# A change to a kernel

A Trainium2 kernel in raw Bass. Each change is traced through the code before it is run; then its result is given, and at the end why.

## The inputs

From the reference program:

~~~python
D_MODEL = 1024
BATCH = 1
SEQ = 512
DEPTH = 2
N_MIXERS = 2
N_HEADS = 16
HEAD_DIM = D_MODEL // N_HEADS
ATTN_WIDTH = N_HEADS * HEAD_DIM
Q_BLOCK = 128
CONV_WIDTH = D_MODEL
CONV_TAPS = 3
PLE_DIM = 256
N_ATTN_LAYERS = (DEPTH + 1) // 2
N_CONV_LAYERS = DEPTH // 2
ATTN_IN_COLS = 4 * ATTN_WIDTH + N_HEADS
CONV_IN_COLS = 4 * CONV_WIDTH
RMS_EPS = 1e-6
kernel_name = "fox_shortconv_interleaved_hybrid"
_drawn_inputs = setup_inputs
def setup_inputs(seed: int = 0) -> dict:
    key = jax.random.key(seed)
    ks = jax.random.split(key, 16)
    f32 = jnp.float32
    d = D_MODEL
    x = jax.random.normal(ks[0], (BATCH, SEQ, d), f32)
    p = jax.random.normal(ks[1], (DEPTH, BATCH, SEQ, PLE_DIM), f32)
    attn_w_in = jax.random.normal(ks[2], (N_ATTN_LAYERS, d, ATTN_IN_COLS), f32) * d ** -0.5
    attn_b_f = jax.random.uniform(ks[3], (N_ATTN_LAYERS, N_HEADS), f32, 1.0, 4.0)
    attn_w_out = jax.random.normal(ks[4], (N_ATTN_LAYERS, ATTN_WIDTH, d), f32) * ATTN_WIDTH ** -0.5
    conv_w_in = jax.random.normal(ks[5], (N_CONV_LAYERS, d, CONV_IN_COLS), f32) * d ** -0.5
    conv_kernel = jax.random.normal(ks[6], (N_CONV_LAYERS, CONV_TAPS, CONV_WIDTH), f32) * CONV_TAPS ** -0.5
    conv_w_out = jax.random.normal(ks[7], (N_CONV_LAYERS, CONV_WIDTH, d), f32) * CONV_WIDTH ** -0.5
    norm_pre = 1.0 + 0.05 * jax.random.normal(ks[8], (DEPTH, d), f32)
    norm_post = 1.0 + 0.05 * jax.random.normal(ks[9], (DEPTH, d), f32)
    pe_norm = 1.0 + 0.05 * jax.random.normal(ks[10], (DEPTH, d), f32)
    pe_w_gate = jax.random.normal(ks[11], (DEPTH, d, d), f32) * d ** -0.5
    pe_w_proj = jax.random.normal(ks[12], (DEPTH, PLE_DIM, d), f32) * PLE_DIM ** -0.5
    return {"x": x, "p": p,
            "attn_w_in": attn_w_in, "attn_b_f": attn_b_f, "attn_w_out": attn_w_out,
            "conv_w_in": conv_w_in, "conv_kernel": conv_kernel, "conv_w_out": conv_w_out,
            "norm_pre": norm_pre, "norm_post": norm_post,
            "pe_norm": pe_norm, "pe_w_gate": pe_w_gate, "pe_w_proj": pe_w_proj}
def setup_inputs(seed=0):
    import zlib
    import numpy as np
    out = dict(_drawn_inputs(seed))
    spreads = {}
    factors = {'pe_norm': 5.23}
    for name, (base, spread) in spreads.items():
        noise = np.random.default_rng([zlib.crc32(name.encode()), seed]).standard_normal(out[name].shape)
        drawn = base * np.exp(spread * noise) if base else spread * noise
        out[name] = __import__('jax').numpy.asarray(drawn.astype(out[name].dtype))
    for name, factor in factors.items():
        out[name] = (out[name] * factor).astype(out[name].dtype)
    return out
~~~

## The kernel

This version passes the check below. Parts that the changes do not touch are left out, as marked.

~~~python
from contextlib import ExitStack
import numpy as np
import concourse.bass as bass
from concourse import mybir
F32 = mybir.dt.float32
F32R = mybir.dt.float32r
ALU = mybir.AluOpType
ACT = mybir.ActivationFunctionType
P = 128
SEQ = 512
D = 1024
KT = D // P
TT = SEQ // P
HEADS = 16
DH = D // HEADS
PAIRS = HEADS // 2
PLE = 256
PLE_KT = PLE // P
TAPS = 3
EPS = 1e-6
MASKED = -1e30
RING = 4
RAW = 2
LOGIT_BUFS = 4
PT_STEP = (TT - 1) * P
PLE_STEPS = KT // 2
WIDE = 2
STEP_QKVZ = 0
TAIL_STEPS = 2 * (KT - 1) + PLE_STEPS
STEP_OUT = [STEP_QKVZ + 4 * PAIRS, STEP_QKVZ + 4 * PAIRS + TAIL_STEPS + 4 * KT]
STEP_PLE = [s + KT - 1 for s in STEP_OUT]
STEP_GATE = [s + PLE_STEPS for s in STEP_PLE]
STEP_CONV = STEP_OUT[0] + TAIL_STEPS
SLOT_QKVZ = 0
SLOT_OUT = [SLOT_QKVZ + 4 * PAIRS, SLOT_QKVZ + 4 * PAIRS + 6 * KT]
SLOT_GATE = [s + KT for s in SLOT_OUT]
SLOT_CONV = SLOT_GATE[0] + KT
SLOTS = SLOT_GATE[1] + KT
PLE_AFTER = [6, 8]
F_PART = 32
TR_BANKS = 3
POOL_TILES = [1, 4]
USE_V = 0
USE_T = -8
ACT_H = [0, 3 * KT]
ACT_U = [KT, 4 * KT]
ACT_G = [2 * KT, 5 * KT]
SCORE_AT = {0: 0, 1: 1, 2: 2, 3: 3, 6: 4, 7: 5, 8: 6, 9: 7}
TRANSPOSE_AT = {3: 0, 4: 1, 5: 2, 6: 3, 9: 4, 10: 5, 11: 6, 12: 7}
PV_AT = {8: 0, 13: 1}
SUM_AT = {9: 0, 14: 1}
WEIGHTS_AT = 2
V_AT = 14
GROUPS = 16
P_AT = 4
NORM_AFTER = KT - 2
BEHIND = 3
def wait(eng, sem, count):
    if not isinstance(count, int) or count > 0:
        eng.wait_ge(sem, count)
def stream(slot):
    return slot + sum(slot > s + after for s in SLOT_OUT for after in PLE_AFTER)
def ple_stream(l, k):
    return stream(SLOT_OUT[l] + PLE_AFTER[k]) + 1
def tile_step(first, m):
    return first + m - (m > WIDE)
def trunk(nc, xT_in, pT_in, weights, f_in, b_f_in, pre_in, post_in, pe_in, taps_in, outT):
    negc_dram = nc.dram_tensor("negc_scratch", [HEADS, SEQ], F32).ap()
    ctx = ExitStack()
    with ctx:
        def sb(name, shape, dt=F32, at=ctx):
            return at.enter_context(nc.sbuf_tensor(name, shape, dt))
        def sem(name):
            return ctx.enter_context(nc.semaphore(name))
        xT = sb("xT", [P, KT, SEQ])
# ... lines 76 to 83 left out
        mean_w = sb("mean_w", [P, P], F32R)
        g_pre = sb("g_pre", [P, 2, KT])
# ... lines 86 to 88 left out
        rs = sb("rs", [P, SEQ])
# ... lines 90 to 103 left out
        f_raw = sb("f_raw", [P, KT, F_PART], at=f_part)
# ... lines 105 to 129 left out
        t_a = [sb(f"t_a{i}", [P, SEQ], at=late) for i in range(2)]
        t_b = [sb(f"t_b{i}", [P, SEQ], at=late) for i in range(2)]
# ... lines 132 to 148 left out
        ps_pj = [ctx.enter_context(nc.psum_tensor(f"ps_pj{i}", [P, SEQ], F32)) for i in range(2)]
        ps_sc = [ctx.enter_context(nc.psum_tensor(f"ps_sc{i}", [P, SEQ], F32)) for i in range(2)]
        ps_tr = [ctx.enter_context(nc.psum_tensor(f"ps_tr{i}", [P, SEQ], F32)) for i in range(TR_BANKS)]
        ps_o = ctx.enter_context(nc.psum_tensor("ps_o", [P, SEQ], F32))
# ... lines 153 to 155 left out
        f_loaded = sem("f_loaded")
        g_loaded = [sem(f"g_loaded{i}") for i in range(5)]
# ... lines 158 to 161 left out
        pj_done = sem("pj_done")
        pj_free = [sem(f"pj_free{i}") for i in range(2)]
# ... lines 164 to 171 left out
        mean_ready = sem("mean_ready")
# ... lines 173 to 175 left out
        act_ready = sem("act_ready")
# ... lines 177 to 211 left out
        g_scaled = sem("g_scaled")
        x_new = sem("x_new")
        y_scaled = sem("y_scaled")
        v_self = sem("v_self")
        g_tanh = sem("g_tanh")
# ... lines 217 to 219 left out
        stored = sem("stored")
        block = ctx.enter_context(nc.Block())
        def count(c, per, m0, jj):
            return c + per * m0 + 2 * per * jj
        def halved(c, per, m0, jj):
            return (c + per * m0) // 2 + per * jj
        def tr_uses(c, m0, jj):
            return c // TR_BANKS + 9 // TR_BANKS * (m0 + 2 * jj)
        def last_step(slot):
            for l in range(2):
                for first_slot, first in ((SLOT_OUT[l], STEP_OUT[l]), (SLOT_GATE[l], STEP_GATE[l])):
                    m = slot - first_slot
                    if 0 <= m < KT:
                        return tile_step(first, m - (m == WIDE))
            return slot + (TAIL_STEPS - 2 * KT) * (slot >= SLOT_CONV)
        def causal(pt, i):
            part = pt[:, i * P:i * P + PT_STEP * (i + 1)]
            return part.rearrange("p (k c) -> p k c", c=PT_STEP)[:, :, 0:P]
        @block.sync
        def _(sp):
            def load_slot(slot, place):
                wait(sp, w_ready, slot - RAW + 1)
                src = weights[bass.ds(slot, 1), :, :].rearrange("o p (k c) -> p (o k) c", c=P)
                sp.dma_start(w_raw[place % RAW][:], src).then_inc(w_loaded[place % RAW], 16)
            def load_bias(a, h):
                wait(sp, logit_ready, 8 * a - 8 + 4 * h + 4)
                for i in range(TT):
                    n = (i + 1) * P
                    row = negc_dram[bass.ds(2 * a + h, 1), 0:n]
                    sp.dma_start(bias[h][:, i, 0:n], row.to_broadcast([P, n])).then_inc(bias_loaded[h], 16)
            sp.dma_start(g_pre[:], pre_in).then_inc(g_loaded[0], 16)
            sp.dma_start(f_raw[:], f_in).then_inc(f_loaded, 16)
            for k in range(KT):
                sp.dma_start(xT[:, k, :], xT_in[k]).then_inc(x_loaded[k], 16)
                if k == 1 or k == 3:
                    load_slot(k // 2, k // 2)
            sp.dma_start(b_f[:], b_f_in).then_inc(g_loaded[1], 16)
            for slot in range(2, 6):
                load_slot(slot, slot)
            sp.dma_start(g_post[:], post_in).then_inc(g_loaded[2], 16)
            sp.dma_start(g_pe[:], pe_in).then_inc(g_loaded[3], 16)
            sp.dma_start(taps[:], taps_in).then_inc(g_loaded[4], 16)
            sp.wait_ge(f_chain, 3)
            sp.dma_start(negc_dram, f_negc[:]).then_inc(negc_stored, 16)
            sp.wait_ge(negc_stored, 16)
            def turn(m):
                load_bias(m, 0)
                load_slot(6 + 4 * m, 6)
                load_slot(7 + 4 * m, 7)
                load_bias(m, 1)
                load_slot(8 + 4 * m, 8)
                load_slot(9 + 4 * m, 9)
            turn(0)
            with sp.Fori(1, PAIRS) as m:
                turn(m)
            after = stream(SLOT_CONV) + RAW
            for slot in range(6 + 4 * PAIRS, after):
                load_slot(slot, slot)
                if slot == 7 + 4 * PAIRS:
                    sp.wait_ge(act_ready, ACT_U[0] + KT)
                    sp.dma_start(p_in[:], pT_in[0]).then_inc(p_loaded, 16)
            with sp.Fori(0, KT) as m:
                for j in range(4):
                    load_slot(4 * m + after + j, after + j)
            sp.wait_ge(p_ready, 1)
            sp.dma_start(p_in[:], pT_in[1]).then_inc(p_loaded, 16)
            for slot in range(after + 4 * KT, stream(SLOTS)):
                load_slot(slot, slot)
            for m in range(KT):
                sp.wait_ge(x_new, 3 * KT + m + 1)
                sp.dma_start(outT[m], xT[:, m, :]).then_inc(stored, 16)
            sp.wait_ge(stored, 16 * KT)
        @block.gpsimd
        def _(pool):
            nc.gpsimd.memset(ident[:], 0.0).then_inc(consts, 1)
            pool.wait_ge(consts, 1)
            nc.gpsimd.affine_select(out=ident[:], in_=ident[:], compare_op=ALU.not_equal, fill=1.0, base=0,
                                    pattern=[[-1, P]], channel_multiplier=1).then_inc(consts, 1)
            nc.gpsimd.memset(mean_f[:], 1.0 / D).then_inc(consts, 1)
            nc.gpsimd.memset(future[:], 0.0).then_inc(consts, 1)
            pool.wait_ge(consts, 4)
            nc.gpsimd.affine_select(out=future[:], in_=future[:], compare_op=ALU.is_ge, fill=MASKED, base=0,
                                    pattern=[[-1, P]], channel_multiplier=1).then_inc(consts, 1)
            pool.wait_ge(consts, 5)
            def weight_lo(slot, place):
                pool.wait_ge(w_hi_done, slot + stream(place) - place + 1)
                if place in [slot + 3 for slot in SLOT_GATE]:
                    pool.wait_ge(w_ready, stream(place))
                nc.gpsimd.tensor_tensor(w_lo[place % RING][:], w_raw[stream(place) % RAW][:], w_hi[place % RING][:],
                                        ALU.subtract).then_inc(w_ready, 1)
            def mask(a, h):
                pool.wait_ge(bias_loaded[h], 64 * a + 64)
                for i in range(TT):
                    diagonal = bias[h][:, i, i * P:(i + 1) * P]
                    nc.gpsimd.tensor_tensor(diagonal, diagonal, future[:], ALU.add).then_inc(bias_ready[h], 1)
            def turn(m):
                weight_lo(3 + 4 * m, 3)
                weight_lo(4 + 4 * m, 4)
                mask(m, 0)
                weight_lo(5 + 4 * m, 5)
                weight_lo(6 + 4 * m, 6)
                mask(m, 1)
            pool.wait_ge(f_hi_done, 1)
            nc.gpsimd.tensor_tensor(f_w[:, :, F_PART:2 * F_PART], f_raw[:], f_w[:, :, 0:F_PART], ALU.subtract
                                    ).then_inc(f_ready, 1)
            for slot in range(3):
                weight_lo(slot, slot)
            with pool.Fori(0, PAIRS) as m:
                turn(m)
            weight_lo(SLOT_OUT[0] + 3, SLOT_OUT[0] + 3)
            def add_square(n):
                if n % KT > 0:
                    pool.wait_ge(sq_ready, n - n // KT)
                    pool.wait_ge(acc_done, n)
                    nc.gpsimd.tensor_tensor(acc[:], acc[:], sq[n % 2][:], ALU.add).then_inc(acc_done, 1)
            for l in range(2):
                pool.wait_ge(rs_ready, 3 * l + 2)
                for m in range(KT):
                    for i, tile in enumerate(POOL_TILES):
                        if m == 2 * i:
                            nc.gpsimd.tensor_tensor(t_b[i][:], yT[:, tile, :], rs[:], ALU.mult).then_inc(y_scaled, 1)
                    add_square(3 * KT * l + KT + m)
                    if m == 4:
                        weight_lo(SLOT_GATE[l] + 3, SLOT_GATE[l] + 3)
                for m in range(KT):
                    for slot in ([4, 5] if m == 0 else [m + 5]):
                        if slot < KT + 3 * (l == 0):
                            weight_lo(SLOT_GATE[l] + slot, SLOT_GATE[l] + slot)
                if l == 0:
                    with pool.Fori(0, KT) as m:
                        for j in range(4):
                            weight_lo(4 * m + SLOT_CONV + 3 + j, SLOT_CONV + 3 + j)
        @block.scalar
        def _(act):
            def weight_hi(slot, place):
                position = stream(place)
                act.wait_ge(w_loaded[position % RAW], 16 * (position // RAW + 1) + (16 // RAW) * (slot - place))
                if place >= RING:
                    act.wait_ge(pj_done, last_step(place - RING) + 1 + (slot - place))
                nc.scalar.copy(w_hi[place % RING][:], w_raw[position % RAW][:]).then_inc(w_hi_done, 1)
            def ple_weight_hi(l, k):
                position = ple_stream(l, k)
                act.wait_ge(w_loaded[position % RAW], 16 * (position // RAW + 1))
                nc.scalar.copy(w_ple_hi[:, k], w_raw[position % RAW][:].rearrange("p k c -> p (k c)")
                               ).then_inc(w_hi_done, 1)
# ... lines 365 to 375 left out
            def norm_sum(n):
                if n == 0:
                    act.wait_ge(x_acc, KT)
                else:
                    act.wait_ge(acc_done, KT * n)
                wait(act, st_done, n)
                nc.scalar.copy(acc_hi[:], acc[:]).then_inc(acc_hi_done, 1)
            def norm_root(n):
                act.wait_ge(st_done, n + 1)
                nc.scalar.activation(root[:], ps_o[:, 0:2 * TT:2], ACT.Sqrt, bias=EPS).then_inc(root_done, 1)
            def norm_spread(n):
                act.wait_ge(spread_done, n + 1)
                nc.scalar.copy(rs[:], ps_o[:]).then_inc(rs_ready, 1)
# ... lines 389 to 412 left out
            def turn(m0, jj, project, attend):
                m = m0 + 2 * jj
                b = m0 % 2
                s = STEP_QKVZ + 4 * m0
                for g in range(GROUPS):
                    if attend and g in TRANSPOSE_AT:
                        pt_round(TRANSPOSE_AT[g], m0, jj)
                    if attend and g in SCORE_AT:
                        score_exp(SCORE_AT[g], m0, jj)
                    if g == 1 and attend:
                        act.wait_ge(pj_free[(s - 1) % 2], halved(STEP_QKVZ - 1, 4, m0, jj) + 1)
                        nc.scalar.activation(z_tanh[:], scaled[1][:], ACT.Tanh, scale=0.5
                                             ).then_inc(z_tanh_done, 1)
                    if g in (4, 5) and project:
                        h = g - 4
                        act.wait_ge(pj_free[s % 2], halved(STEP_QKVZ, 4, m0, jj) + 1)
                        for r in range(2):
                            last = nc.scalar.copy(q_hi[b][h][r * DH:r * DH + DH, :], scaled[0][h * DH:h * DH + DH, :])
                        last.then_inc(q_hi_done, 1)
                    if g == 8 and project:
                        act.wait_ge(pj_free[(s + 1) % 2], halved(STEP_QKVZ + 1, 4, m0, jj) + 1)
                        for h in range(2):
                            own = slice(h * DH, h * DH + DH)
                            last = nc.scalar.copy(k_st[b][h][own, :], scaled[1][own, :])
                        last.then_inc(k_hi_done, 1)
                    if g == WEIGHTS_AT and not project:
                        weight_hi(SLOT_OUT[0] + 3, SLOT_OUT[0] + 3)
                    if g % 4 == WEIGHTS_AT and project:
                        weight_hi(count(3 + g // 4, 4, m0, jj), 3 + 4 * m0 + g // 4)
                    if not attend and g == 3:
                        act.wait_ge(f_chain, 1)
                        nc.scalar.activation(f_ln[:], f_abs[:], ACT.Exp, scale=-1.0).then_inc(f_act, 1)
                        act.wait_ge(f_act, 1)
                        nc.scalar.activation(f_ln[:], f_ln[:], ACT.Ln, bias=1.0).then_inc(f_act, 1)
                    if attend and g in SUM_AT:
                        head_half(SUM_AT[g], m0, jj)
                    if g == V_AT and project:
                        n = USE_V
                        act.wait_ge(tr_done, count(USE_V + 1, 9, m0, jj))
                        wait(act, pv_done, count(0, 2, m0, jj))
                        dst = v_st[:].rearrange("p t (a b c) -> p t a b c", a=2, c=DH)
                        src = ps_tr[n % TR_BANKS][:].rearrange("p (t h c) -> p t h c", h=2, c=DH)
                        for h in range(2):
                            last = nc.scalar.copy(dst[:, :, h, h, :], src[:, :, h, :])
                        last.then_inc(v_hi_done, 1)
                    if attend and g == GROUPS - 1:
                        act.wait_ge(u_ready, m)
                        nc.scalar.copy(act_hi[1][:, bass.ds(m - 1, 1), :], o_u[:].rearrange("p (o c) -> p o c", o=1)
                                       ).then_inc(act_hi_done, 1)
# ... lines 462 to 474 left out
            for l in range(2):
# ... lines 476 to 478 left out
                for m in range(KT):
# ... lines 480 to 483 left out
                    else:
                        act.wait_ge(pj_done, s + 1)
                        bank = ps_pj[s % 2]
                    square(3 * KT * l + m, bank[:])
                    if m == 0:
                        act.wait_ge(g_loaded[2], 16)
                    last = nc.scalar.activation(yT[:, m, :], bank[:], ACT.Copy, scale=g_post[:, l, m:m + 1])
                    if m != WIDE:
                        last.then_inc(pj_free[s % 2], 1)
                    if m < KT - 1:
                        weight_hi(SLOT_OUT[l] + m + 4, SLOT_OUT[l] + m + 4)
# ... lines 495 to 501 left out
                norm_spread(3 * l + 1)
                act.wait_ge(g_loaded[3], 16)
                def ple_copy(m):
                    s = STEP_PLE[l] + m
                    act.wait_ge(pj_done, s + 1)
                    nc.scalar.copy(pleT[:, m, :], ps_pj[s % 2][:]).then_inc(pj_free[s % 2], 1)
                ple_copy(0)
                ple_copy(1)
                for m in range(KT):
                    act.wait_ge(x_new, 2 * KT * l + m + 1)
                    nc.scalar.activation(a_g[:, m, :], xT[:, m, :], ACT.Copy, scale=g_pe[:, l, m:m + 1]
                                         ).then_inc(act_hi_done, 1)
                    square(3 * KT * l + KT + m, xT[:, m, :])
                    if m + 2 < PLE_STEPS:
                        ple_copy(m + 2)
                    if m == 4:
                        weight_hi(SLOT_GATE[l] + 3, SLOT_GATE[l] + 3)
                def gate_copy(m):
                    wait(act, g_scaled, KT * l + m - 1)
                    if m == WIDE:
                        act.wait_ge(wide_done, 2 * l + 2)
                        nc.scalar.copy(g_raw[m % 2][:], ps_wide[:]).then_inc(g_copied, 1)
                    else:
                        s = tile_step(STEP_GATE[l], m)
                        act.wait_ge(pj_done, s + 1)
                        nc.scalar.copy(g_raw[m % 2][:], ps_pj[s % 2][:]).then_inc(pj_free[s % 2], 1)
                def gate_weight(m):
                    if m < KT + 3 * (l == 0):
                        weight_hi(SLOT_GATE[l] + m, SLOT_GATE[l] + m)
# ... lines 531 to 536 left out
                def gate_next(m):
                    if l == 0 and m >= 0:
                        act.wait_ge(x_new, KT + m + 1)
                        nc.scalar.activation(a_h[:, m, :], xT[:, m, :], ACT.Copy, scale=g_pre[:, 1, m:m + 1]
                                             ).then_inc(act_hi_done, 1)
                        square(2 * KT + m, xT[:, m, :])
                for m in range(KT):
                    if m >= 2 and m != WIDE + 1:
                        gate_copy(m)
                    if m > 0:
                        gate_weight(m + 4)
                    act.wait_ge(g_scaled, KT * l + m + 1)
                    nc.scalar.activation(t_b[m % 2][:], t_a[m % 2][:], ACT.Tanh, scale=0.5).then_inc(g_tanh, 1)
                    if m == WIDE:
                        gate_copy(m + 1)
                    gate_next(m - 1)
                gate_next(KT - 1)
                if l == 0:
                    norm_sum(3)
                    norm_root(3)
                    norm_spread(3)
                    with act.Fori(0, KT) as m:
# ... lines 559 to 561 left out
                        sz = STEP_CONV + 3
                        act.wait_ge(pj_free[sz % 2], sz // 2 + 1 + 2 * m)
                        nc.scalar.activation(cv_t[:], cv_z[:], ACT.Tanh, scale=0.5).then_inc(cz_tanh, 1)
                        act.wait_ge(cv_self, 6 * m + 6)
                        nc.scalar.copy(act_hi[0][:, bass.ds(m, 1), :], cv_z[:].rearrange("p (o c) -> p o c", o=1)
                                       ).then_inc(act_hi_done, 1)
        @block.vector
        def _(dve):
# ... lines 570 to 579 left out
            dve.wait_ge(consts, 3)
            nc.vector.tensor_copy(mean_w[:], mean_f[:]).then_inc(mean_ready, 1)
            nc.vector.memset(ones_f[:], 1.0).then_inc(mean_ready, 1)
            for k in range(KT):
                dve.wait_ge(act_hi_done, k + 1)
                nc.vector.scalar_tensor_tensor(act_lo[0][:, k, :], xT[:, k, :], g_pre[:, 0, k:k + 1],
                                               act_hi[0][:, k, :], ALU.mult, ALU.subtract
                                               ).then_inc(act_ready, 1)
                dve.wait_ge(x_sq, k + 1)
                if k == 0:
                    nc.vector.tensor_copy(acc[:], sq[0][:]).then_inc(x_acc, 1)
                else:
                    dve.wait_ge(x_acc, k)
                    nc.vector.tensor_tensor(acc[:], acc[:], sq[k % 2][:], ALU.add).then_inc(x_acc, 1)
            dve.wait_ge(f_half_done, 1)
            nc.vector.tensor_tensor(f_x[0][:], ps_sc[0][0:HEADS, :], f_half[:], ALU.add).then_inc(f_self, 1)
            norm(0)
            def f_logits():
                dve.wait_ge(f_self, 1)
                nc.vector.tensor_tensor(f_x[1][:], f_x[0][:], rs[0:HEADS, :], ALU.mult).then_inc(f_self, 1)
                dve.wait_ge(g_loaded[1], 16)
                dve.wait_ge(f_self, 2)
                nc.vector.tensor_scalar(f_x[0][:], f_x[1][:], b_f[:], None, ALU.add).then_inc(f_self, 1)
                dve.wait_ge(f_self, 3)
                nc.vector.scalar_tensor_tensor(f_abs[:], f_x[0][:], -1.0, f_x[0][:], ALU.mult, ALU.max
                                               ).then_inc(f_chain, 1)
            def f_sums():
                dve.wait_ge(f_act, 2)
                nc.vector.scalar_tensor_tensor(f_x[1][:], f_x[0][:], 0.0, f_ln[:], ALU.min, ALU.subtract
                                               ).then_inc(f_chain, 1)
                dve.wait_ge(mean_ready, 2)
                dve.wait_ge(f_chain, 2)
                nc.vector.tensor_tensor_scan(f_negc[:], ones_f[:], f_x[1][:], 0.0, ALU.mult, ALU.subtract
                                             ).then_inc(f_chain, 1)
# ... lines 614 to 638 left out
            def head_sum(h, m0, jj):
                dve.wait_ge(o_half_done, count(h - 1, 2, m0, jj))
                own = slice(h * DH, h * DH + DH)
                nc.vector.tensor_tensor(o_u[own, :], ps_o[own, :], o_half[own, :], ALU.add).then_inc(o_free, 1)
# ... lines 643 to 717 left out
            def add_square(n):
                if n % KT > 0:
                    dve.wait_ge(sq_ready, n - n // KT)
                    dve.wait_ge(acc_done, n)
                    nc.vector.tensor_tensor(acc[:], acc[:], sq[n % 2][:], ALU.add).then_inc(acc_done, 1)
            def chain(ins):
                ins.then_inc(v_self, 1)
                chained[0] += 1
                return chained[0]
            for l in range(2):
# ... lines 728 to 733 left out
                def slot_lo(slot):
                    lo, hi = (w[slot % RING][:].rearrange("p k c -> p (k c)") for w in (w_lo, w_hi))
                    weight_lo(stream(slot), lo, hi)
# ... lines 737 to 750 left out
                for m in range(-1, KT + 1):
                    if 0 <= m < KT:
# ... lines 753 to 756 left out
                        else:
                            dve.wait_ge(v_self, links[m])
                            branch = t_a[m % 2]
                        nc.vector.tensor_tensor(xT[:, m, :], xT[:, m, :], branch[:], ALU.add).then_inc(x_new, 1)
                    if m > 0:
                        dve.wait_ge(act_hi_done, ACT_G[l] + m)
                        nc.vector.scalar_tensor_tensor(a_g[1][:, m - 1, :], xT[:, m - 1, :], g_pe[:, l, m - 1:m],
                                                       a_g[0][:, m - 1, :], ALU.mult, ALU.subtract
                                                       ).then_inc(act_ready, 1)
                    if m + 1 < KT and m + 1 not in POOL_TILES:
                        links[m + 1] = chain(nc.vector.tensor_tensor(t_a[(m + 1) % 2][:], yT[:, m + 1, :], rs[:],
                                                                     ALU.mult))
                norm(3 * l + 2)
                def gate_rest(m):
                    if l == 0 and m >= 0:
                        dve.wait_ge(act_hi_done, ACT_H[1] + m + 1)
                        nc.vector.scalar_tensor_tensor(a_h[1][:, m, :], xT[:, m, :], g_pre[:, 1, m:m + 1],
                                                       a_h[0][:, m, :], ALU.mult, ALU.subtract
                                                       ).then_inc(act_ready, 1)
                        add_square(2 * KT + m)
                def gate_scale(m):
                    if m == WIDE:
                        dve.wait_ge(g_copied, l + 1)
                    else:
                        s = tile_step(STEP_GATE[l], m)
                        dve.wait_ge(pj_free[s % 2], s // 2 + 1)
                    nc.vector.tensor_tensor(t_a[m % 2][:], g_raw[m % 2][:], rs[:], ALU.mult).then_inc(g_scaled, 1)
                gate_scale(0)
                for m in range(KT):
                    if m == 0:
                        gate_scale(1)
                    elif m > 1:
                        gate_scale(m)
                    dve.wait_ge(g_tanh, KT * l + m + 1)
                    ple = pleT[:, m, :] if m < PLE_STEPS else ps_ple[m - PLE_STEPS][:]
                    link = chain(nc.vector.scalar_tensor_tensor(t_a[m % 2][:], t_b[m % 2][:], 1.0, ple,
                                                                ALU.add, ALU.mult))
                    dve.wait_ge(v_self, link)
                    nc.vector.scalar_tensor_tensor(xT[:, m, :], t_a[m % 2][:], 0.5, xT[:, m, :], ALU.mult, ALU.add
                                                   ).then_inc(x_new, 1)
                    gate_rest(m - 1)
                gate_rest(KT - 1)
                if l == 1:
                    continue
                nc.vector.memset(cv_w[:, 0:TAPS - 1], 0.0).then_inc(cv_pad, 1)
                norm(3)
                link = chain(nc.vector.tensor_tensor(rs2[:], rs[:], rs[:], ALU.mult))
                dve.wait_ge(v_self, link)
                dve.wait_ge(cv_pad, 1)
                dve.wait_ge(g_loaded[4], 16)
                with dve.Fori(0, KT) as m:
                    s = [STEP_CONV + j for j in range(4)]
                    bank = [ps_pj[i % 2] for i in s]
                    dve.wait_ge(pj_done, 4 * m + s[0] + 1)
                    nc.vector.tensor_tensor(cv_c[:], bank[0][:], rs2[:], ALU.mult).then_inc(pj_free[s[0] % 2], 1)
                    dve.wait_ge(pj_free[s[0] % 2], 2 * m + s[0] // 2 + 1)
                    dve.wait_ge(pj_done, 4 * m + s[1] + 1)
                    nc.vector.tensor_tensor(cv_w[:, TAPS - 1:TAPS - 1 + SEQ], bank[1][:], cv_c[:], ALU.mult
                                            ).then_inc(pj_free[s[1] % 2], 1)
                    dve.wait_ge(pj_free[s[1] % 2], 2 * m + s[1] // 2 + 1)
                    nc.vector.tensor_scalar(cv_y[0][:], cv_w[:, 2:2 + SEQ], taps[:, 2, bass.ds(m, 1)], None, ALU.mult
                                            ).then_inc(cv_self, 1)
                    dve.wait_ge(cv_self, 6 * m + 1)
                    nc.vector.scalar_tensor_tensor(cv_y[1][:], cv_w[:, 1:1 + SEQ], taps[:, 1, bass.ds(m, 1)],
                                                   cv_y[0][:], ALU.mult, ALU.add).then_inc(cv_self, 1)
                    dve.wait_ge(cv_self, 6 * m + 2)
                    nc.vector.scalar_tensor_tensor(cv_y[0][:], cv_w[:, 0:SEQ], taps[:, 0, bass.ds(m, 1)],
                                                   cv_y[1][:], ALU.mult, ALU.add).then_inc(cv_self, 1)
                    dve.wait_ge(cv_self, 6 * m + 3)
                    dve.wait_ge(pj_done, 4 * m + s[2] + 1)
                    nc.vector.tensor_tensor(cv_y[1][:], bank[2][:], cv_y[0][:], ALU.mult
                                            ).then_inc(pj_free[s[2] % 2], 1)
                    dve.wait_ge(pj_done, 4 * m + s[3] + 1)
                    nc.vector.tensor_tensor(cv_z[:], bank[3][:], rs[:], ALU.mult).then_inc(pj_free[s[3] % 2], 1)
                    dve.wait_ge(cz_tanh, m + 1)
                    nc.vector.scalar_tensor_tensor(cv_t[:], cv_t[:], 1.0, cv_z[:], ALU.add, ALU.mult
# ... lines 833 to 835 left out
                                                   ).then_inc(cv_self, 1)
                    dve.wait_ge(cv_self, 6 * m + 5)
                    nc.vector.tensor_tensor(cv_z[:], cv_y[1][:], cv_t[:], ALU.mult).then_inc(cv_self, 1)
                    dve.wait_ge(act_hi_done, m + ACT_U[1] + 1)
                    tile = bass.ds(m, 1)
                    nc.vector.tensor_tensor(act_lo[0][:, tile, :], cv_z[:].rearrange("p (o c) -> p o c", o=1),
                                            act_hi[0][:, tile, :], ALU.subtract).then_inc(act_ready, 1)
        @block.tensor
        def _(pe):
            def products(bank, place, a, ks, first, last, w=None):
                for k in ks:
                    w_h = w_hi[place % RING][:, k, :] if w is None else w[k][0]
                    w_l = w_lo[place % RING][:, k, :] if w is None else w[k][1]
                    nc.tensor.matmul(bank[:], w_h, a[0][:, k, :], start=k == first, stop=False)
                    nc.tensor.matmul(bank[:], w_h, a[1][:, k, :], start=False, stop=False)
                    end = nc.tensor.matmul(bank[:], w_l, a[0][:, k, :], start=False, stop=k == last)
                return end
            act0, act1 = (act_hi[0], act_lo[0]), (act_hi[1], act_lo[1])
            def transposes(n, tiles):
                for t, tile in enumerate(tiles):
                    last = nc.tensor.transpose(ps_tr[n % TR_BANKS][:, t * P:(t + 1) * P], tile, ident[:])
                last.then_inc(tr_done, 1)
            def norm_sum(n):
                pe.wait_ge(acc_ready, n + 1)
                pe.wait_ge(mean_ready, 2)
                wait(pe, rs_ready, n)
                for t in range(TT):
                    tokens, column = slice(t * P, (t + 1) * P), ps_o[:, 2 * t:2 * t + 2]
                    nc.tensor.matmul(column, acc_hi[:, tokens], mean_w[:, 0:2], start=True, stop=False)
                    last = nc.tensor.matmul(column, acc_lo[:, tokens], mean_w[:, 0:2], start=False, stop=True)
                last.then_inc(st_done, 1)
            def norm_spread(n):
                pe.wait_ge(r_row_done, n + 1)
                for t in range(TT):
                    last = nc.tensor.transpose(ps_o[:, t * P:(t + 1) * P], r_row[:, t, :], ident[:])
                last.then_inc(spread_done, 1)
            pe.wait_ge(f_ready, 1)
            for k in range(KT + BEHIND):
                if k < KT:
                    pe.wait_ge(act_ready, k + 1)
                    nc.tensor.matmul(ps_sc[0][0:2 * F_PART, :], f_w[:, k, :], act_hi[0][:, k, :], start=k == 0,
                                     stop=False)
                    end = nc.tensor.matmul(ps_sc[0][0:2 * F_PART, :], f_w[:, k, :], act_lo[0][:, k, :], start=False,
                                           stop=k == KT - 1)
                    if k == KT - 1:
                        end.then_inc(f_done, 1)
                if k >= BEHIND:
                    if k == BEHIND:
                        pe.wait_ge(w_ready, SLOT_QKVZ + 1)
                    end = products(ps_pj[STEP_QKVZ % 2], SLOT_QKVZ, act0, [k - BEHIND], 0, KT - 1)
            end.then_inc(pj_done, 1)
            pe.wait_ge(w_ready, SLOT_QKVZ + 2)
            for k in range(KT):
                if k == 1:
                    norm_sum(0)
                if k == 4:
                    norm_spread(0)
                end = products(ps_pj[(STEP_QKVZ + 1) % 2], SLOT_QKVZ + 1, act0, [k], 0, KT - 1)
            end.then_inc(pj_done, 1)
            def turn(m0, jj, project, attend):
                b = m0 % 2
                for g in range(GROUPS):
                    j = g // 4
                    s = STEP_QKVZ + 4 * m0 + j
                    if attend and g in TRANSPOSE_AT:
                        u = TRANSPOSE_AT[g]
                        pe.wait_ge(prob_ready, count(u + 1 - 8, 8, m0, jj))
                        wait(pe, tr_free[(USE_T + u) % TR_BANKS], tr_uses(USE_T + u, m0, jj))
                        transposes(USE_T + u, [logit[u % LOGIT_BUFS][:, k * P:(k + 1) * P] for k in range(u % TT + 1)])
                    if g == V_AT and project:
                        sv = STEP_QKVZ + 4 * m0 + 2
                        pe.wait_ge(pj_free[sv % 2], halved(STEP_QKVZ + 2, 4, m0, jj) + 1)
                        wait(pe, tr_free[USE_V % TR_BANKS], tr_uses(USE_V, m0, jj))
                        transposes(USE_V, [scaled[0][:, t * P:(t + 1) * P] for t in range(TT)])
                    if attend and g in SCORE_AT:
                        u = SCORE_AT[g]
                        h, i = u // TT, u % TT
                        if g == 0:
                            pe.wait_ge(qk_ready, count(0, 1, m0, jj))
                        if m0 == 1 and g == 0:
                            pe.wait_ge(f_chain, 1)
                        wait(pe, logit_ready, count(u - 8 - 1, 8, m0, jj))
                        queries, keys = slice(i * P, (i + 1) * P), slice(0, (i + 1) * P)
                        nc.tensor.matmul(ps_sc[u % 2][:, keys], q_hi[1 - b][h][:, queries], k_st[1 - b][h][:, keys],
                                         start=True, stop=False)
                        nc.tensor.matmul(ps_sc[u % 2][:, keys], q_lo[1 - b][h][:, queries], k_st[1 - b][h][:, keys],
                                         start=False, stop=True).then_inc(sc_done, 1)
                    if project and (m0 > 0 or j >= 2):
                        if g % 4 == 0:
                            pe.wait_ge(w_ready, count(SLOT_QKVZ + j + 1, 4, m0, jj))
                            wait(pe, pj_free[s % 2], halved(STEP_QKVZ + j, 4, m0, jj))
                        k = 2 * (g % 4)
                        end = products(ps_pj[s % 2], s, act0, [k, k + 1], 0, KT - 1)
                        if g % 4 == 3:
                            end.then_inc(pj_done, 1)
                    elif not project and g < 2 * (KT - 1):
                        j, k = g // (KT - 1), g % (KT - 1)
                        s = STEP_OUT[0] + j
                        if k == 0:
                            pe.wait_ge(w_ready, SLOT_OUT[0] + j + 1)
                            pe.wait_ge(pj_free[s % 2], s // 2)
                        if j == 0:
                            pe.wait_ge(act_ready, ACT_U[0] + k + 1)
                        products(ps_pj[s % 2], SLOT_OUT[0] + j, act1, [k], 0, KT - 1)
                    if attend and g in PV_AT:
                        h = PV_AT[g]
                        n = USE_T + 4 * h + 3
                        pe.wait_ge(tr_free[n % TR_BANKS], tr_uses(n, m0, jj) + 1)
                        wait(pe, o_free, count(h - 2, 2, m0, jj))
                        for k in range(TT):
                            cols = slice(k * PT_STEP + k * P, k * PT_STEP + SEQ)
                            v = v_st[:, k, h * P:(h + 1) * P]
                            nc.tensor.matmul(ps_o[:, k * P:SEQ], v, pt_hi[:, cols], start=k == 0, stop=False)
                            last = nc.tensor.matmul(ps_o[:, k * P:SEQ], v, pt_lo[:, cols], start=False,
                                                    stop=k == TT - 1)
                        last.then_inc(pv_done, 1)
            turn(0, 0, True, False)
            turn(1, 0, True, True)
            with pe.Fori(0, (PAIRS - 2) // 2) as jj:
                turn(2, jj, True, True)
                turn(3, jj, True, True)
            turn(PAIRS, 0, False, True)
            def weights_ready(slot, more=0):
                pe.wait_ge(w_ready, stream(slot) + 1 + more)
            def step(s, slot, a, tiles, from_k=0, between={}):
                weights_ready(slot)
                pe.wait_ge(pj_free[s % 2], s // 2)
                for k in range(from_k, KT):
                    if k in between:
                        between[k]()
                    pe.wait_ge(act_ready, tiles + k + 1)
                    end = products(ps_pj[s % 2], slot, a, [k], 0, KT - 1)
                end.then_inc(pj_done, 1)
            def side_by_side(s, slot, a, tiles, wide=False, between={}, from_k=0):
                for k in range(from_k, KT):
                    if k in between:
                        between[k]()
                    pe.wait_ge(act_ready, tiles + k + 1)
                    for j in range(2):
                        if k == 0:
                            weights_ready(slot + j)
                            pe.wait_ge(pj_free[(s + j) % 2], (s + j) // 2)
                        end = products(ps_pj[(s + j) % 2], slot + j, a, [k], 0, KT - 1)
                        if k == KT - 1:
                            end.then_inc(pj_done, 1)
                    if wide:
                        if k == 0:
                            weights_ready(slot + WIDE)
                        end = products(ps_wide, slot + WIDE, a, [k], 0, KT - 1)
                        if k == KT - 1:
                            end.then_inc(wide_done, 1)
            for l in range(2):
                a_u, a_g = (act1, act0) if l == 0 else (act0, act1)
# ... lines 989 to 995 left out
                pe.wait_ge(w_ready, ple_stream(l, PLE_KT - 1) + 1)
                def ple_tile(bank, m):
                    w = [(w_ple_hi[:, k, m * P:(m + 1) * P], w_ple_lo[:, k, m * P:(m + 1) * P])
                         for k in range(PLE_KT)]
                    return products(bank, 0, (p_hi, p_lo), range(PLE_KT), 0, PLE_KT - 1, w)
                for m in range(PLE_STEPS, KT):
                    ple_tile(ps_ple[m - PLE_STEPS], m)
                    if m == NORM_AFTER:
                        norm_sum(3 * l + 1)
                norm_spread(3 * l + 1)
                for m in range(PLE_STEPS):
                    s = STEP_PLE[l] + m
                    pe.wait_ge(pj_free[s % 2], s // 2)
                    ple_tile(ps_pj[s % 2], m).then_inc(pj_done, 1)
                side_by_side(STEP_GATE[l], SLOT_GATE[l], a_g, ACT_G[l], True,
                             {KT - 1: lambda: norm_sum(3 * l + 2)})
                for m in range(WIDE + 1, KT):
                    step(tile_step(STEP_GATE[l], m), SLOT_GATE[l] + m, a_g, ACT_G[l],
                         between={1: lambda: norm_spread(3 * l + 2)} if m == WIDE + 1 else {})
                if l == 0:
                    side_by_side(STEP_CONV, SLOT_CONV, act1, ACT_H[1],
                                 between={KT - 2: lambda: norm_sum(3), KT - 1: lambda: norm_spread(3)})
                    def conv_steps(m, js):
                        for j in js:
                            s, slot = STEP_CONV + j, SLOT_CONV + j
                            weights_ready(slot, 4 * m)
                            pe.wait_ge(pj_free[s % 2], 2 * m + s // 2)
                            end = products(ps_pj[s % 2], slot, act1, range(KT), 0, KT - 1)
                            end.then_inc(pj_done, 1)
                    conv_steps(0, [2, 3])
                    with pe.Fori(1, KT) as m:
                        conv_steps(m, range(4))
def slots(w):
    n = w.shape[1] // P
    return w.reshape(KT, P, n, P).transpose(2, 1, 0, 3).reshape(n, P, D)
# ... lines 1031 to 1041 left out
def kernel(**inputs):
# ... lines 1043 to 1061 left out
    args = [nc.dram_tensor(name, v.shape, mybir.dt.from_np(v.dtype), kind="ExternalInput").ap()
            for name, v in arrays.items()]
    out = nc.dram_tensor("out_0", (KT, P, SEQ), F32, kind="ExternalOutput").ap()
# ... lines 1065 to 1068 left out
~~~

## The check

Each version is built for the chip and then run in the instruction-level simulator with its race detector on. The run must end, and the outputs must be finite and agree with the reference within bounds. A version can fail by a data race, a semaphore race, a deadlock, NaN or inf, wrong values, a read of memory that it has not written, or a refusal by the build. The simulator fills memory that was never written with NaN and refuses most reads of bytes that still belong to an earlier tile.

## Change 1, to the kernel above

~~~diff
--- before.py
+++ after.py
@@ -52,8 +52,9 @@
 WEIGHTS_AT = 2
 V_AT = 14
 GROUPS = 16
+WARM_UP = 36
 P_AT = 4
-NORM_AFTER = KT - 2
+NORM_AFTER = KT - 3
 BEHIND = 3
 def wait(eng, sem, count):
     if not isinstance(count, int) or count > 0:
@@ -232,6 +233,9 @@
                     if 0 <= m < KT:
                         return tile_step(first, m - (m == WIDE))
             return slot + (TAIL_STEPS - 2 * KT) * (slot >= SLOT_CONV)
+        def parts(l, m):
+            n = 2 if l == 1 and m == KT - 1 else 1
+            return [slice(i * SEQ // n, (i + 1) * SEQ // n) for i in range(n)]
         def causal(pt, i):
             part = pt[:, i * P:i * P + PT_STEP * (i + 1)]
             return part.rearrange("p (k c) -> p k c", c=PT_STEP)[:, :, 0:P]
@@ -247,10 +251,11 @@
                     n = (i + 1) * P
                     row = negc_dram[bass.ds(2 * a + h, 1), 0:n]
                     sp.dma_start(bias[h][:, i, 0:n], row.to_broadcast([P, n])).then_inc(bias_loaded[h], 16)
-            sp.dma_start(g_pre[:], pre_in).then_inc(g_loaded[0], 16)
-            sp.dma_start(f_raw[:], f_in).then_inc(f_loaded, 16)
             for k in range(KT):
                 sp.dma_start(xT[:, k, :], xT_in[k]).then_inc(x_loaded[k], 16)
+                if k == 0:
+                    sp.dma_start(g_pre[:], pre_in).then_inc(g_loaded[0], 16)
+                    sp.dma_start(f_raw[:], f_in).then_inc(f_loaded, 16)
                 if k == 1 or k == 3:
                     load_slot(k // 2, k // 2)
             sp.dma_start(b_f[:], b_f_in).then_inc(g_loaded[1], 16)
@@ -286,9 +291,10 @@
             for slot in range(after + 4 * KT, stream(SLOTS)):
                 load_slot(slot, slot)
             for m in range(KT):
-                sp.wait_ge(x_new, 3 * KT + m + 1)
-                sp.dma_start(outT[m], xT[:, m, :]).then_inc(stored, 16)
-            sp.wait_ge(stored, 16 * KT)
+                for i, tokens in enumerate(parts(1, m)):
+                    sp.wait_ge(x_new, 3 * KT + m + i + 1)
+                    sp.dma_start(outT[m, :, tokens], xT[:, m, tokens]).then_inc(stored, 16)
+            sp.wait_ge(stored, 16 * (KT + 1))
         @block.gpsimd
         def _(pool):
             nc.gpsimd.memset(ident[:], 0.0).then_inc(consts, 1)
@@ -517,6 +523,8 @@
                     if m == 4:
                         weight_hi(SLOT_GATE[l] + 3, SLOT_GATE[l] + 3)
                 def gate_copy(m):
+                    if l == 1 and m == KT - 1:
+                        return
                     wait(act, g_scaled, KT * l + m - 1)
                     if m == WIDE:
                         act.wait_ge(wide_done, 2 * l + 2)
@@ -545,8 +553,10 @@
                         gate_copy(m)
                     if m > 0:
                         gate_weight(m + 4)
-                    act.wait_ge(g_scaled, KT * l + m + 1)
-                    nc.scalar.activation(t_b[m % 2][:], t_a[m % 2][:], ACT.Tanh, scale=0.5).then_inc(g_tanh, 1)
+                    for i, tokens in enumerate(parts(l, m)):
+                        act.wait_ge(g_scaled, KT * l + m + i + 1)
+                        nc.scalar.activation(t_b[m % 2][:, tokens], t_a[m % 2][:, tokens], ACT.Tanh, scale=0.5
+                                             ).then_inc(g_tanh, 1)
                     if m == WIDE:
                         gate_copy(m + 1)
                     gate_next(m - 1)
@@ -775,6 +785,13 @@
                                                        ).then_inc(act_ready, 1)
                         add_square(2 * KT + m)
                 def gate_scale(m):
+                    if l == 1 and m == KT - 1:
+                        for i, tokens in enumerate(parts(l, m)):
+                            s = tile_step(STEP_GATE[l], m)
+                            dve.wait_ge(pj_done, s + i + 1)
+                            nc.vector.tensor_tensor(t_a[m % 2][:, tokens], ps_pj[(s + i) % 2][:, tokens], rs[:, tokens],
+                                                    ALU.mult).then_inc(g_scaled, 1)
+                        return
                     if m == WIDE:
                         dve.wait_ge(g_copied, l + 1)
                     else:
@@ -787,13 +804,14 @@
                         gate_scale(1)
                     elif m > 1:
                         gate_scale(m)
-                    dve.wait_ge(g_tanh, KT * l + m + 1)
                     ple = pleT[:, m, :] if m < PLE_STEPS else ps_ple[m - PLE_STEPS][:]
-                    link = chain(nc.vector.scalar_tensor_tensor(t_a[m % 2][:], t_b[m % 2][:], 1.0, ple,
-                                                                ALU.add, ALU.mult))
-                    dve.wait_ge(v_self, link)
-                    nc.vector.scalar_tensor_tensor(xT[:, m, :], t_a[m % 2][:], 0.5, xT[:, m, :], ALU.mult, ALU.add
-                                                   ).then_inc(x_new, 1)
+                    for i, tokens in enumerate(parts(l, m)):
+                        dve.wait_ge(g_tanh, KT * l + m + i + 1)
+                        link = chain(nc.vector.scalar_tensor_tensor(t_a[m % 2][:, tokens], t_b[m % 2][:, tokens], 1.0,
+                                                                    ple[:, tokens], ALU.add, ALU.mult))
+                        dve.wait_ge(v_self, link)
+                        nc.vector.scalar_tensor_tensor(xT[:, m, tokens], t_a[m % 2][:, tokens], 0.5, xT[:, m, tokens],
+                                                       ALU.mult, ALU.add).then_inc(x_new, 1)
                     gate_rest(m - 1)
                 gate_rest(KT - 1)
                 if l == 1:
@@ -842,13 +860,14 @@
                                             act_hi[0][:, tile, :], ALU.subtract).then_inc(act_ready, 1)
         @block.tensor
         def _(pe):
-            def products(bank, place, a, ks, first, last, w=None):
+            def products(bank, place, a, ks, first, last, w=None, tokens=slice(0, SEQ)):
                 for k in ks:
                     w_h = w_hi[place % RING][:, k, :] if w is None else w[k][0]
                     w_l = w_lo[place % RING][:, k, :] if w is None else w[k][1]
-                    nc.tensor.matmul(bank[:], w_h, a[0][:, k, :], start=k == first, stop=False)
-                    nc.tensor.matmul(bank[:], w_h, a[1][:, k, :], start=False, stop=False)
-                    end = nc.tensor.matmul(bank[:], w_l, a[0][:, k, :], start=False, stop=k == last)
+                    out = bank[:, tokens]
+                    nc.tensor.matmul(out, w_h, a[0][:, k, tokens], start=k == first, stop=False)
+                    nc.tensor.matmul(out, w_h, a[1][:, k, tokens], start=False, stop=False)
+                    end = nc.tensor.matmul(out, w_l, a[0][:, k, tokens], start=False, stop=k == last)
                 return end
             act0, act1 = (act_hi[0], act_lo[0]), (act_hi[1], act_lo[1])
             def transposes(n, tiles):
@@ -869,6 +888,9 @@
                 for t in range(TT):
                     last = nc.tensor.transpose(ps_o[:, t * P:(t + 1) * P], r_row[:, t, :], ident[:])
                 last.then_inc(spread_done, 1)
+            pe.wait_ge(mean_ready, 2)
+            for _ in range(WARM_UP):
+                nc.tensor.matmul(ps_tr[0][:, 0:P], mean_w[:], mean_w[:], start=True, stop=True)
             pe.wait_ge(f_ready, 1)
             for k in range(KT + BEHIND):
                 if k < KT:
@@ -879,6 +901,8 @@
                                            stop=k == KT - 1)
                     if k == KT - 1:
                         end.then_inc(f_done, 1)
+                if k == KT + BEHIND - 1:
+                    norm_sum(0)
                 if k >= BEHIND:
                     if k == BEHIND:
                         pe.wait_ge(w_ready, SLOT_QKVZ + 1)
@@ -886,9 +910,7 @@
             end.then_inc(pj_done, 1)
             pe.wait_ge(w_ready, SLOT_QKVZ + 2)
             for k in range(KT):
-                if k == 1:
-                    norm_sum(0)
-                if k == 4:
+                if k == 2:
                     norm_spread(0)
                 end = products(ps_pj[(STEP_QKVZ + 1) % 2], SLOT_QKVZ + 1, act0, [k], 0, KT - 1)
             end.then_inc(pj_done, 1)
@@ -957,15 +979,17 @@
             turn(PAIRS, 0, False, True)
             def weights_ready(slot, more=0):
                 pe.wait_ge(w_ready, stream(slot) + 1 + more)
-            def step(s, slot, a, tiles, from_k=0, between={}):
+            def step(s, slot, a, tiles, tokens_in_turn=(slice(0, SEQ),), between={}):
                 weights_ready(slot)
-                pe.wait_ge(pj_free[s % 2], s // 2)
-                for k in range(from_k, KT):
-                    if k in between:
-                        between[k]()
-                    pe.wait_ge(act_ready, tiles + k + 1)
-                    end = products(ps_pj[s % 2], slot, a, [k], 0, KT - 1)
-                end.then_inc(pj_done, 1)
+                for i, tokens in enumerate(tokens_in_turn):
+                    bank = (s + i) % 2
+                    pe.wait_ge(pj_free[bank], (s + i) // 2)
+                    for k in range(KT):
+                        if k in between:
+                            between[k]()
+                        pe.wait_ge(act_ready, tiles + k + 1)
+                        end = products(ps_pj[bank], slot, a, [k], 0, KT - 1, tokens=tokens)
+                    end.then_inc(pj_done, 1)
             def side_by_side(s, slot, a, tiles, wide=False, between={}, from_k=0):
                 for k in range(from_k, KT):
                     if k in between:
@@ -1007,11 +1031,11 @@
                     s = STEP_PLE[l] + m
                     pe.wait_ge(pj_free[s % 2], s // 2)
                     ple_tile(ps_pj[s % 2], m).then_inc(pj_done, 1)
-                side_by_side(STEP_GATE[l], SLOT_GATE[l], a_g, ACT_G[l], True,
-                             {KT - 1: lambda: norm_sum(3 * l + 2)})
+                side_by_side(STEP_GATE[l], SLOT_GATE[l], a_g, ACT_G[l], True)
+                norm_sum(3 * l + 2)
                 for m in range(WIDE + 1, KT):
-                    step(tile_step(STEP_GATE[l], m), SLOT_GATE[l] + m, a_g, ACT_G[l],
-                         between={1: lambda: norm_spread(3 * l + 2)} if m == WIDE + 1 else {})
+                    step(tile_step(STEP_GATE[l], m), SLOT_GATE[l] + m, a_g, ACT_G[l], parts(l, m),
+                         between={2: lambda: norm_spread(3 * l + 2)} if m == WIDE + 1 else {})
                 if l == 0:
                     side_by_side(STEP_CONV, SLOT_CONV, act1, ACT_H[1],
                                  between={KT - 2: lambda: norm_sum(3), KT - 1: lambda: norm_spread(3)})
~~~

### Trace

1. Hunks in order.
 - `WARM_UP = 36`; `NORM_AFTER` becomes 5.
 - `parts(l, m)`: two 256-token halves for l=1, m=7, else one slice of 512.
 - SP: `g_pre` and `f_raw` loads move behind `xT` tile 0 (`g_loaded[0]`, `f_loaded`, `x_loaded`).
 - SP stores: tile 7 in two DMAs, `stored` total 16*9.
 - ACT: `gate_copy` returns for the last tile; tanh runs per part (`g_scaled`, `g_tanh`, `t_a`, `t_b`).
 - DVE: `gate_scale` reads `ps_pj` directly for the last tile; the gate tail runs per part (`v_self`, `x_new`).
 - PE `products`: a `tokens` argument.
 - PE start: 36 matmuls into `ps_tr[0][:, 0:P]`.
 - PE: `norm_sum(0)` moves into step 0, `norm_spread(0)` from k=4 to k=2.
 - PE `step`: loses `from_k`, gains `tokens_in_turn`.
 - PE gate: `norm_sum(3l+2)` after `side_by_side`, spread at k=2, `parts` passed.

2. Constants. TAIL_STEPS = 14+4 = 18; STEP_OUT = [32, 82]; STEP_PLE = [39, 89]; STEP_GATE = [43, 93]; STEP_CONV = 50. `tile_step(93, 7)` = 99, so the halves use steps 99 (bank 1) and 100 (bank 0).

3. SP reorder. Does any count depend on the order of the loads? `g_loaded[0]`, `f_loaded` and each `x_loaded[k]` belong to one load each, so a swap changes no threshold. The moved DMAs have no wait in front, and `load_slot(0, 0)` still comes at k=1. No dependency is added.

4. Warm-up. `pe.wait_ge(mean_ready, 2)` needs both increments, from the `mean_w` copy and the `ones_f` memset, so `mean_w` is wholly written. Could DVE need PE before `mean_ready`? In the old code PE's first matmul waited for `act_ready` 1, which DVE gives after both `mean_ready` lines; whatever precedes them therefore never needed a PE result. No cycle.
 Operands: `mean_w[:]` is 128x128 F32R on both sides, output 128 fp32 columns, inside one bank; the Trainium skill's PSUM page sets the limit at 512 columns.

5. What becomes of `ps_tr[0]`? Its first later printed writer is `transposes(USE_V, ...)` in turn(0), n=0, also on PE. The tensor-engine page says matmuls start and complete in program order, so the warm-up writes land first. `transposes` overwrites four 128-column blocks, and the printed V copy on ACT waits for `tr_done`. Each warm-up matmul has `start=True, stop=True`, leaving no open sum. Nothing printed reads the warm-up values.

6. `norm_sum(0)` at k=10, before the last product of step 0. Question: does `acc_ready` 1 need `pj_done` 1, which now comes later? DVE reaches `norm(0)` after `f_half_done`. The body producing it is left out, but its PE source `f_done` is incremented at k=7, ahead of k=10. ACT's `norm_sum(0)` waits for `x_acc` 8, which DVE gives without PE.
 ACT waits on `pj_done` only in `weight_hi` with place >= 4; the first is slot 4, at g=6 of turn(0). At g=3 that turn waits for `f_chain` 1, which DVE computes from `rs`, so ACT's norm lies ahead of slot 4. No cycle on these lines; ACT's exact startup sequence is left out.

7. Banks there: step 0 accumulates in `ps_pj[0]`, the norm in `ps_o`. A start in one bank does not clear the other's bits. `norm_spread(0)` at k=2 still waits for `r_row_done` 1, made from the root of `st_done`; PE has already issued those sums. `w_ready` 2 formerly preceded `norm_sum(0)`, so it cannot need that norm's result.

8. NORM_AFTER = 5. PE runs PLE tiles 4, 5, then `norm_sum(3l+1)`, then 6, 7. Tile 6 gains earlier waits and loses none. `acc_ready` there needs squares of the out tiles, all issued before the loop. The reader of `ps_ple[2]`, DVE's gate tail, comes later. DVE's omitted norm body keeps its own waits.

9. `norm_sum(3l+2)` after `side_by_side`. Could its k=7 need the result of this norm? It waits for `act_ready` of `a_g` tile 7, which DVE writes before `norm(3l+2)`; `pj_free` and weights were waited for at k=0. Not a cycle. The spread at k=2 of tile 3 follows the same `pj_free` wait as at k=1, and `ps_o` stays protected by `wait(pe, rs_ready, n)` and `r_row_done`.

10. `step` with the default tuple: one pass, bank s%2, wait s//2, as before. For 99: `pj_free[1] >= 49`; odd steps 1..97 are 49, the last freed by `gate_copy(5)`. For 100: `pj_free[0] >= 50`; even steps 0..98 are 50, the last freed by `gate_copy(6)`. Those copies wait for `g_scaled` 12 and 13, given before tile 7, so no cycle. Lines 989 to 995 may hold other `step` calls; a `from_k` passed there would be refused, and those lines are not printed.

11. Last tile on DVE: `dve.wait_ge(pj_done, s + i + 1)` gives 100, then 101; only PE increments, in order. Half 0 reads bank 1 columns 0:256 while PE fills bank 0 columns 256:512: separate banks. Exactly the columns written are read. Nobody waits for the missing `pj_free` of 99.
 Each instruction has one PSUM input: `ps_pj` beside SBUF `rs`, later `ps_ple` beside SBUF `t_b`. DVE already used `rs` for tiles 0 to 6.

12. Counts. `g_scaled` is 15 after tile 6, then 16, 17; ACT waits for 16, 17. `g_tanh` the same, DVE waits for 16, 17. `x_new` is 24 after l=1's residual, 31 after tile 6, then 32, 33; SP waits 24+7+i+1 = 32, 33. `stored`: 7+2 DMAs give 144 = 16*9.

13. Overlap between halves. DVE writes `t_a[1][:, 0:256]` after `g_tanh` 16, while ACT may read columns 256:512: disjoint. The earlier ACT read of `t_a[1]`, tile 5, is closed by DVE's wait for `g_tanh` 14. `t_b[1]` is rewritten after `g_scaled` 16, itself behind tile 5's update, whose chain was awaited through `v_self`. The read of `t_a` after each chain waits for its own `link`. SP reads `xT[:, 7, 0:256]` while DVE writes 256:512, again disjoint, with `x_new` closing each half.

14. Weights of the last slot are read by both halves and no later slot replaces them. `products` slices `a[0][:, k, tokens]` and `bank[:, tokens]` with matching widths 256 or 512; each half opens with `start=True` at k=0 in a bank already released.

15. Weighing: no fault found. The riskiest new access is DVE's direct read of `ps_pj` for the last tile, closed by `dve.wait_ge(pj_done, s + i + 1)` with PE's in-order completion; the reuse of bank 0 is closed by `pe.wait_ge(pj_free[bank], (s + i) // 2)` at 50. What remains open lies in omitted lines, mainly other `step` calls. The forecast is that this version will pass.

Verdict before the run: it passes the check (chance of passing: 90 in 100).

### Result

The version passed the check.

## Why change 1 passed

A near version failed with a data race:

~~~text
PsumBankConflict: PSUM bank conflict (core 0): DVE READ(ps_pj1) and the earlier PE WRITE(ps_pj1) both use PSUM bank 1, partitions 0-31, and nothing orders them: the earlier instruction is PE instruction #2992 and engine DVE is only synchronized with PE instructions through #2972.
Prior Instruction I-4874 :  PE Matmult out=[dt.float32@ps_pj1_set+256:[[512, 128], [1, 256]]] in=[dt.float32r@act1_lo_set+3328:[[4096, 128], [1, 256]], dt.float32r@w_hi3_set+768:[[1024, 128], [1, 128]]] start_tensor_calc=False stop_tensor_calc=False tile_size=(128, 128) tile_position=(0, 0) 
[cut]
~~~

From that version to this one:

~~~diff
--- before.py
+++ after.py
@@ -790,5 +790,5 @@
                             s = tile_step(STEP_GATE[l], m)
                             dve.wait_ge(pj_done, s + i + 1)
-                            nc.vector.tensor_tensor(t_a[m % 2][:, tokens], ps_pj[s % 2][:, tokens], rs[:, tokens],
+                            nc.vector.tensor_tensor(t_a[m % 2][:, tokens], ps_pj[(s + i) % 2][:, tokens], rs[:, tokens],
                                                     ALU.mult).then_inc(g_scaled, 1)
                         return
@@ -982,11 +982,12 @@
             def step(s, slot, a, tiles, tokens_in_turn=(slice(0, SEQ),), between={}):
                 weights_ready(slot)
-                pe.wait_ge(pj_free[s % 2], s // 2)
-                for tokens in tokens_in_turn:
+                for i, tokens in enumerate(tokens_in_turn):
+                    bank = (s + i) % 2
+                    pe.wait_ge(pj_free[bank], (s + i) // 2)
                     for k in range(KT):
                         if k in between:
                             between[k]()
                         pe.wait_ge(act_ready, tiles + k + 1)
-                        end = products(ps_pj[s % 2], slot, a, [k], 0, KT - 1, tokens=tokens)
+                        end = products(ps_pj[bank], slot, a, [k], 0, KT - 1, tokens=tokens)
                     end.then_inc(pj_done, 1)
             def side_by_side(s, slot, a, tiles, wide=False, between={}, from_k=0):
~~~

The place where it could most easily have broken is the last gate tile, step 99. DVE now reads PSUM directly for token half 0 while PE is already computing half 1.

In the near version both halves went to `ps_pj[s % 2]`, bank 1. The wait on `pj_done` 100 let DVE start on half 0, and it ordered nothing against half 1. The message shows that pair: `DVE READ(ps_pj1)` against PE #2992, with DVE synchronized only through #2972. The PE write is at `ps_pj1_set+256`, with operands `act1_lo_set+3328` (6*512 + 256) and `w_hi3_set+768` (6*128). That is the second matmul of k=6 in half 1, the 20th of that half, and 2972 + 20 = 2992. So #2972 is the last matmul of half 0.

The columns are disjoint, but the checker counts by bank. The Trainium skill's PSUM page states the same for the chip: two engines on one bank and quadrant collide even at disjoint columns. The near version on a chip: not run.

The passing version takes `bank = (s + i) % 2`, so half 1 fills bank 0 while DVE reads `ps_pj[(s + i) % 2]`, bank 1. `pe.wait_ge(pj_free[bank], (s + i) // 2)` holds half 1 until `pj_free[0]` is 50, which `gate_copy(6)` completes. DVE then reads bank 0 only after `pj_done` 101.

The trace in hindsight. The forecast was right. Steps 10 and 11 decided it: separate banks, with the counts 49, 50, 100 and 101, all of which recount correctly.

Step 6 is false in "ACT waits on `pj_done` only in `weight_hi` with place >= 4". ACT also waits on it in the output-tile loop, in `ple_copy` and in `gate_copy`. All of these come after the startup, so the conclusion there stands.

Steps 6 and 7 rested partly on left-out lines (the ACT startup, `f_half_done`, the making of `r_row`). The doubt in step 10 about a `from_k` passed to `step` in left-out lines is settled by the build. The pass also shows no cycle from the moved norm calls in the simulator. It settles nothing about the chip.

To carry over. When a tile is split so that one engine reads its first part from PSUM while PE computes the next, check that the parts lie in different banks or at least different quadrants, since disjoint columns of one bank and quadrant still conflict. Then recount the wait that frees the second bank.
